# A change to a kernel

A Trainium2 kernel in Tile for eight cores. Each change is traced through the code before it is run; then its result is given, and at the end why.

## The inputs

From the reference program:

~~~python
D_MODEL = 2048
BATCH = 1
SEQ = 256
DEPTH = 1
CHUNK = 64
Q_BLOCK = 128
ATT_HEADS = 4
ATT_HEAD_DIM = 128
ATT_V_DIM = 2 * ATT_HEAD_DIM
ATT_WIDTH = ATT_HEADS * ATT_V_DIM
ROPE_THETA = 10000.0
CONV_CH = D_MODEL - ATT_WIDTH
CONV_WIDTH = 31
QK_COLS = ATT_HEADS * 2 * ATT_HEAD_DIM
IN_COLS = 2 * QK_COLS + ATT_WIDTH + 2 * CONV_CH
MIX_WIDTH = ATT_WIDTH + CONV_CH
FFN_HIDDEN = int(math.ceil(8 * D_MODEL / 3 / 256) * 256)
EPS = 1e-6
LN_EPS = 1e-5
kernel_name = "hybrid_diffattn_conformerconv_block"
_drawn_inputs = setup_float32
def setup_float32(seed: int = 0) -> dict:
    key = jax.random.key(0)
    ks = jax.random.split(key, 20)
    f32 = jnp.float32
    L = DEPTH
    d = ATT_HEAD_DIM
    nrm = lambda k, shape, s: jax.random.normal(k, shape, f32) * s
    return {
        "x": jax.random.normal(ks[0], (BATCH, SEQ, D_MODEL), f32),
        "norm1_g": 1.0 + nrm(ks[1], (L, D_MODEL), 0.02),
        "w_in": nrm(ks[2], (L, D_MODEL, IN_COLS), D_MODEL ** -0.5),
        "q_norm_g": 1.0 + nrm(ks[3], (L, d), 0.02),
        "k_norm_g": 1.0 + nrm(ks[4], (L, d), 0.02),
        "lambda_q1": nrm(ks[5], (L, d), 0.1),
        "lambda_k1": nrm(ks[6], (L, d), 0.1),
        "lambda_q2": nrm(ks[7], (L, d), 0.1),
        "lambda_k2": nrm(ks[8], (L, d), 0.1),
        "subln_g": 1.0 + nrm(ks[9], (L, ATT_V_DIM), 0.02),
        "conv_w": nrm(ks[10], (L, CONV_WIDTH, 1, CONV_CH), CONV_WIDTH ** -0.5),
        "conv_b": nrm(ks[11], (L, CONV_CH), 0.02),
        "conv_ln_g": 1.0 + nrm(ks[12], (L, CONV_CH), 0.02),
        "conv_ln_b": nrm(ks[13], (L, CONV_CH), 0.02),
        "w_out": nrm(ks[14], (L, MIX_WIDTH, D_MODEL), MIX_WIDTH ** -0.5),
        "norm2_g": 1.0 + nrm(ks[15], (L, D_MODEL), 0.02),
        "w_gate": nrm(ks[16], (L, D_MODEL, FFN_HIDDEN), D_MODEL ** -0.5),
        "w_up": nrm(ks[17], (L, D_MODEL, FFN_HIDDEN), D_MODEL ** -0.5),
        "w_down": nrm(ks[18], (L, FFN_HIDDEN, D_MODEL), FFN_HIDDEN ** -0.5),
    }
def setup_float32(seed=0):
    import zlib
    import numpy as np
    out = dict(_drawn_inputs(seed))
    spreads = {}
    factors = {'norm1_g': 2.857,
     'q_norm_g': 5.88,
     'k_norm_g': 5.66,
     'lambda_k2': 3.823,
     'subln_g': 5.333,
     'conv_b': 3.369,
     'conv_ln_g': 6.362,
     'conv_ln_b': 7.004,
     'norm2_g': 4.373}
    for name, (base, spread) in spreads.items():
        noise = np.random.default_rng([zlib.crc32(name.encode()), seed]).standard_normal(out[name].shape)
        drawn = base * np.exp(spread * noise) if base else spread * noise
        out[name] = __import__('jax').numpy.asarray(drawn.astype(out[name].dtype))
    for name, factor in factors.items():
        out[name] = (out[name] * factor).astype(out[name].dtype)
    return out
def setup_inputs():
    return {k: jnp.asarray(v).astype(jnp.bfloat16) for k, v in setup_float32(0).items()}
~~~

## The kernel

This version passes the check below.

~~~python
import numpy as np
import concourse.bass as bass
from concourse import mybir
BF = mybir.dt.bfloat16
F32 = mybir.dt.float32
ALU = mybir.AluOpType
ACTF = mybir.ActivationFunctionType
AX = mybir.AxisListType
S8 = ("core_a", "core_b", "hbm")
NT = 31
EPS = 1e-6
LN_EPS = 1e-5
def input_shard_spec():
    return {
        "conv_w": (None, None, None, S8),
        "conv_b": (None, S8),
        "conv_ln_g": (None, S8),
        "conv_ln_b": (None, S8),
        "w_out": (None, None, S8),
        "norm2_g": (None, S8),
        "w_gate": (None, None, S8),
        "w_up": (None, None, S8),
        "w_down": (None, S8, None),
    }
def _tables():
    d = 128
    inv = 10000.0 ** (-np.arange(0, d, 2, dtype=np.float32) / d)
    ang = np.arange(256, dtype=np.float32)[:, None] * inv[None, :].astype(np.float32)
    cos, sin = np.cos(ang), np.sin(ang)
    cs = np.concatenate([cos, sin], axis=1).astype(np.float32)
    eye = np.eye(128, dtype=np.float32)
    fold = np.concatenate([np.eye(64), np.eye(64)], axis=0).astype(np.float32)
    ab = np.zeros((128, 2), np.float32)
    ab[:64, 0] = 1.0
    ab[64:, 1] = -1.0
    f16 = np.zeros((128, 160), np.float32)
    f16[np.arange(128), 32 + np.arange(128) % 16] = 1.0
    blob = np.concatenate([eye, fold, ab], axis=1).astype(np.float32)
    mask = np.zeros((2, 128, 64), np.float32)
    mask[0, 0, :] = -1e30
    return cs, blob, mask.reshape(256, 64), eye, f16
def kernel(tc, ins, outs):
    nc = tc.nc
    cs_np, blob_np, mask_np, eye_np, f16_np = _tables()
    cs_d = nc.inline_tensor(cs_np, name="cs_tab")
    blob_d = nc.inline_tensor(blob_np, name="blob_tab")
    mask_d = nc.inline_tensor(mask_np, name="mask_tab")
    eye_d = nc.inline_tensor(eye_np, name="eye_tab")
    f16_d = nc.inline_tensor(f16_np, name="f16_tab")
    with (
        tc.sbuf_pool(name="sb", bufs=1) as sb,
        tc.sbuf_pool(name="wk", bufs=2) as wk,
        tc.psum_pool(name="ps", bufs=2) as ps,
    ):
        _body(tc, nc, ins, outs, sb, wk, ps, cs_d, blob_d, mask_d, eye_d, f16_d)
def _body(tc, nc, ins, outs, sb, wk, ps, cs_d, blob_d, mask_d, eye_d, f16_d):
    A = nc.scalar
    V = nc.vector
    G = nc.gpsimd
    T = nc.tensor
    x = ins["x"]
    ET = mybir.EngineType
    def pj(shape, dt=F32):
        return ps.tile(shape, dt, tag="pj", bufs=3, name="pj")
    def sm(shape, dt=F32):
        return ps.tile(shape, dt, tag="sm", bufs=3, name="sm")
    def tp(shape, dt=F32):
        return ps.tile(shape, dt, tag="tp", bufs=2, name="tp")
    def after(inst, other):
        tc.add_manual_dep(
            inst.ins,
            other.ins.name,
            mybir.DependencyInfo(mybir.DependencyClass.Sync, mybir.DependencyReason.DATA),
            reason="pace",
        )
    CH = [(h, c * 512, 512) for h in range(2) for c in range(4)][:-1] + [(1, 1536, 256), (1, 1792, 256)]
    lnR = [sb.tile([8, 256], F32, name=f"lnR{h}") for h in range(2)]
    rU = [sb.tile([128, 8, 128], BF, name=f"rU{h}") for h in range(2)]
    rA = [sb.tile([128, 8, 2, 64], BF, name=f"rA{h}") for h in range(2)]
    hgR = [sb.tile([128, 8, 2, 128], BF, name=f"hgR{h}") for h in range(2)]
    h2R = [sb.tile([8, 128], F32, name=f"h2R{h}") for h in range(2)]
    hres = sb.tile([48, 8, 256], F32, name="hres")
    eR = [sb.tile([128, n], BF, name=f"eR{i}") for i, (_, _, n) in enumerate(CH)]
    oR = [sb.tile([128, n], BF, name=f"oR{i}") for i, (_, _, n) in enumerate(CH)]
    recv = lnR + rU + rA + hgR + h2R + [hres] + eR + oR
    A.preload_act_table_set("natural_log_exp_and_others")
    pid = nc.sync.partition_id()
    par = pid % 2
    hd = pid // 2
    pidv = V.partition_id()
    parv = pidv % 2
    with tc.collective(
        replica_groups=[list(range(8))], shared_outs=[r[:] for r in recv], sems=len(recv) + 1
    ) as cc, tc.manual_schedule():
        sems = list(cc.sems)
        si = [0]
        def send(dst, src, **pat):
            s = sems[si[0]]
            si[0] += 1
            inc = cc.remote_dma_broadcast_einops(dst, src, remote_sem=s, **pat)
            cc.wait_inc(s, inc, acquire=[dst])
        def allgather(dst, src, pat):
            send(dst[:], src, repeat=pat)
        identb = sb.tile([128, 128], BF, name="identb")
        G.memset(identb[:], 0.0)
        G.affine_select(
            out=identb[:], in_=identb[:], compare_op=ALU.not_equal, fill=1.0, base=0, pattern=[[-1, 128]], channel_multiplier=1
        )
        onesb = sb.tile([128, 128], BF, name="onesb")
        onesf = sb.tile([128, 128], F32, name="onesf")
        V.memset(onesb[:], 1.0)
        V.memset(onesf[:], 1.0)
        onesm = sb.tile([8, 128], F32, name="onesm")
        V.memset(onesm[:], 1.0 / 1024)
        uT = sb.tile([128, 286], BF, name="uT")
        V.memset(uT[:, 0:30], 0.0)
        qTp = sb.tile([128, 2, 2, 128], F32, name="qTp")
        V.memset(qTp[:], 0.0)
        epsc = sb.tile([128, 2], F32, name="epsc")
        V.memset(epsc[:, 0:1], EPS)
        V.memset(epsc[:, 1:2], LN_EPS)
        e6 = epsc[:, 0:1]
        e5 = epsc[:, 1:2]
        act = sb.tile([128, 6, 256], BF, name="act")
        V.memset(act[64:128, 5, :], 0.0)
        w_in = ins["w_in"]
        xr = [sb.tile([128, 2048], BF, name=f"xr{h}", tag="x4", bufs=2) for h in range(2)]
        vt1 = sb.tile([16, 128], BF, name="vt1")
        vtA = sb.tile([34, 128], BF, name="vtA")
        vtB = sb.tile([8, 128], BF, name="vtB")
        blob = sb.tile([128, 194], F32, name="blob")
        f16 = sb.tile([128, 160], F32, name="f16")
        gqb = sb.tile([128, 128], BF, name="gqb")
        gkb = sb.tile([128, 128], BF, name="gkb")
        csk = sb.tile([128, 2, 128], F32, name="csk")
        csq = sb.tile([128, 128], F32, name="csq")
        sel = sb.tile([128, 64], F32, name="sel")
        maskf = sb.tile([128, 64], F32, name="maskf")
        xs = sb.tile([128, 2, 256], BF, name="xs")
        def wslice(k0, k1, off, n):
            return w_in[0, k0 * 128 : k1 * 128, bass.ds(off, n)].rearrange("(k p) n -> p k n", p=128)
        def w8(nm):
            return sb.tile([128, 16, 256], BF, name=nm, tag="w8", bufs=4)
        wgg = w8("wgg")
        wk_ = w8("wk_")
        wq = w8("wq")
        wv = w8("wv")
        def load_w(wt, off):
            r = []
            for kh in range(2):
                r.append(
                    nc.sync.dma_start(
                        out=wt[:, kh * 8 : kh * 8 + 8, :], in_=wslice(kh * 8, kh * 8 + 8, hd * 256 + off, 256)
                    )
                )
            return r
        sd = nc.sync.dma_start
        sd(out=vt1[:], in_=ins["norm1_g"][0, :].rearrange("(a b) -> a b", b=128))
        for hf in range(2):
            for c in range(2):
                sd(
                    out=xr[hf][:, c * 1024 : (c + 1) * 1024],
                    in_=x[0, hf * 128 : (hf + 1) * 128, c * 1024 : (c + 1) * 1024],
                )
        G.dma_start(out=vtA[0:31, :], in_=ins["conv_w"][0, :, 0, :])
        G.dma_start(out=vtA[31:32, :], in_=ins["conv_b"][:, :])
        G.dma_start(out=vtA[32:33, :], in_=ins["conv_ln_g"][:, :])
        G.dma_start(out=vtA[33:34, :], in_=ins["conv_ln_b"][:, :])
        for i, n in enumerate(("lambda_q1", "lambda_q2", "lambda_k1", "lambda_k2")):
            G.dma_start(out=vtB[4 + i : 5 + i, :], in_=ins[n][:, :])
        load_w(wk_, 1024)
        A.dma_start(out=gkb[:], in_=ins["k_norm_g"][0, :].partition_broadcast(128))
        A.dma_start(out=csk[:], in_=cs_d[:, :].rearrange("(h p) c -> p h c", p=128))
        A.dma_start(out=vtB[0:2, :], in_=ins["norm2_g"][0, :].rearrange("(a b) -> a b", b=128))
        A.dma_start(out=vtB[2:4, :], in_=ins["subln_g"][0, :].rearrange("(a b) -> a b", b=128))
        for q in range(2):
            sd(out=csq[q * 64 : q * 64 + 64, :], in_=cs_d[bass.ds(par * 64 + 128 * q, 64), :])
        sd(out=gqb[:], in_=ins["q_norm_g"][0, :].partition_broadcast(128))
        load_w(wq, 0)
        sd(out=sel[:], in_=eye_d[:, bass.ds(par * 64, 64)])
        sd(out=blob[:], in_=blob_d[:, :])
        for kh in range(2):
            for g in range(2):
                sd(
                    out=wgg[:, kh * 8 : kh * 8 + 8, g * 128 : g * 128 + 128],
                    in_=wslice(kh * 8, kh * 8 + 8, pid * 128 + (3072 + 1024 * g), 128),
                )
        sd(out=maskf[:], in_=mask_d[bass.ds(par * 128, 128), :])
        paced = load_w(wv, 2048)
        sd(out=f16[:], in_=f16_d[:, :])
        sd(out=xs[:], in_=x[0, :, bass.ds(pid * 256, 256)].rearrange("(h p) n -> p h n", p=128))
        def pace(i):
            if len(paced) >= 4:
                after(i, paced[-4])
            paced.append(i)
        wo = sb.tile([128, 16, 256], BF, name="wo")
        for q in (2, 3, 0, 1):
            pace(
                nc.sync.dma_start(
                    out=wo[:, q * 4 : q * 4 + 4, :],
                    in_=ins["w_out"][0, q * 512 : q * 512 + 512, :].rearrange("(k p) n -> p k n", p=128),
                )
            )
        xh = sb.tile([128, 16, 256], BF, name="xh", tag="x8", bufs=2)
        xl = sb.tile([128, 16, 256], BF, name="xl", tag="x8", bufs=2)
        wgu = {}
        GC = (0, 256, 448)
        def load_gu(gi):
            c0 = GC[gi]
            for g, n in enumerate(("w_gate", "w_up")):
                t = sb.tile([128, 16, 256], BF, name=f"wgu{gi}{g}", **({"tag": ("w8b", "x8")[gi - 1], "bufs": 2} if gi else {}))
                for q in range(4):
                    pace(
                        nc.sync.dma_start(
                            out=t[:, q * 4 : q * 4 + 4, :],
                            in_=ins[n][0, q * 512 : q * 512 + 512, c0 : c0 + 256].rearrange("(k p) n -> p k n", p=128),
                        )
                    )
                wgu[gi, g] = t
        wd = []
        wd2 = [None]
        def load_wd(js):
            for j in js:
                m = 64 if j == 5 else 128
                if j % 2 == 0:
                    wd2[0] = sb.tile([128, 2, 2048], BF, name=f"wd{j}", tag="w8", bufs=4)
                t = wd2[0][:, j % 2, :]
                for c in range(2):
                    pace(
                        nc.sync.dma_start(
                            out=t[0:m, c * 1024 : c * 1024 + 1024],
                            in_=ins["w_down"][0, j * 128 : j * 128 + m, c * 1024 : c * 1024 + 1024],
                        )
                    )
                wd.append(t)
        load_gu(0)
        identf = blob[:, 0:128]
        foldJ = blob[:, 128:192]
        g1p = sm([128, 16], BF)
        T.transpose(g1p[:], vt1[:], identb[0:16, 0:16])
        g1 = sb.tile([128, 16], F32, name="g1")
        V.tensor_copy(g1[:], g1p[:])
        ms1 = sb.tile([128, 2], F32, name="ms1")
        rs1 = sb.tile([128, 2], F32, name="rs1")
        epk = sb.tile([128, 2], F32, name="epk")
        def rows_of(hf):
            return slice(hf * 128, hf * 128 + 128)
        def xt_chunk(hf, c):
            rows = rows_of(hf)
            kb = slice(c * 4, c * 4 + 4)
            p = tp([128, 4, 128], BF)
            for i in range(4):
                T.transpose(p[:, i, :], xr[hf][:, (c * 4 + i) * 128 : (c * 4 + i + 1) * 128], identb[:])
            t = wk.tile([128, 4, 128], F32, name="xt", tag="xt", bufs=5)
            V.tensor_tensor(t[:], p[:], g1[:, kb].unsqueeze(2).to_broadcast([128, 4, 128]), op=ALU.mult)
            A.activation(xh[:, kb, rows], t[:], ACTF.Copy)
            return lambda e: e.tensor_tensor(xl[:, kb, rows], t[:], xh[:, kb, rows], op=ALU.subtract)
        dg = sb.tile([128, NT, 128], BF, name="dg")
        def msq(hf):
            junk = dg[:, 0:16, :].rearrange("p a b -> p (a b)")
            A.activation(junk, xr[hf][:], ACTF.Square, accum_out=ms1[:, hf : hf + 1])
            lns = wk.tile([128, 1], F32, name="lns", tag="lns")
            A.activation(lns[:], ms1[:, hf : hf + 1], ACTF.Ln, bias=e6, scale=1.0 / 2048)
            A.activation(rs1[:, hf : hf + 1], lns[:], ACTF.Exp, scale=-0.5)
        bg = []
        def fill(us):
            while bg and us > 0:
                try:
                    us -= next(bg[0])
                except StopIteration:
                    bg.pop(0)
        def drain(g):
            for _ in g:
                pass
        Ck = sb.tile([128, 2, 128], F32, name="Ck")
        Sk = sb.tile([128, 2, 128], F32, name="Sk")
        Cq = sb.tile([128, 128], F32, name="Cq")
        Sq = sb.tile([128, 128], F32, name="Sq")
        kT = sb.tile([128, 2, 256], F32, name="kT")
        vv = [sb.tile([128, 256], BF, name=f"vv{h}") for h in range(2)]
        pg = {}
        def g_gagg(hf):
            p = pj([128, 256])
            pg[hf] = p
            for kb in range(16):
                T.matmul(p[:], lhsT=xh[:, kb, rows_of(hf)], rhs=wgg[:, kb, :], start=kb == 0, stop=kb == 15)
                yield 0.134
        def normrope(p, ep, C, S):
            ss = wk.tile([128, 2], F32, name="ss", tag="ss")
            jk = wk.tile([128, 128], BF, name="jk", tag="jk")
            for c in range(2):
                A.activation(jk[:], p[:, c * 128 : c * 128 + 128], ACTF.Square, accum_out=ss[:, c : c + 1])
            rs = wk.tile([128, 2], F32, name="rsx", tag="rsx")
            A.activation(rs[:], ss[:], ACTF.Ln, bias=ep, scale=1.0 / 128)
            A.activation(rs[:], rs[:], ACTF.Exp, scale=-0.5)
            pv = p[:].rearrange("p (c d) -> p c d", c=2)
            t1 = wk.tile([128, 2, 128], F32, name="t1", tag="t1")
            t2 = wk.tile([128, 2, 128], F32, name="t2", tag="t2")
            V.tensor_tensor(t1[:], pv, C.unsqueeze(1).to_broadcast([128, 2, 128]), op=ALU.mult)
            V.tensor_tensor(t2[:, :, 0:64], pv[:, :, 64:128], S[:, 0:64].unsqueeze(1).to_broadcast([128, 2, 64]), op=ALU.mult)
            V.tensor_tensor(t2[:, :, 64:128], pv[:, :, 0:64], S[:, 64:128].unsqueeze(1).to_broadcast([128, 2, 64]), op=ALU.mult)
            V.tensor_tensor(t1[:], t1[:], t2[:], op=ALU.add)
            V.tensor_tensor(t1[:], t1[:], rs[:].unsqueeze(2).to_broadcast([128, 2, 128]), op=ALU.mult)
            return t1
        tr = {}
        def g_k(hf):
            p = pj([128, 256])
            for i in range(32):
                kb = i % 16
                xx = xh[:, kb, rows_of(hf)] if i < 16 else xl[:, kb, rows_of(hf)]
                T.matmul(p[:], lhsT=xx, rhs=wk_[:, kb, :], start=i == 0, stop=i == 31)
                yield 0.134
            tr["k", hf] = normrope(p, epk[:, hf : hf + 1], Ck[:, hf, :], Sk[:, hf, :])
        def k_T(hf):
            pt = sm([128, 2, 128])
            for c in range(2):
                T.transpose(pt[:, c, :], tr["k", hf][:, c, :], identf)
            V.tensor_copy(kT[:, :, rows_of(hf)], pt[:])
        def g_q():
            p = pj([128, 256])
            for i in range(32):
                kb = i % 16
                xx = xqh[:, kb, :] if i < 16 else xql[:, kb, :]
                T.matmul(p[:], lhsT=xx, rhs=wq[:, kb, :], start=i == 0, stop=i == 31)
                yield 0.134
            tr["q"] = normrope(p, epq[:], Cq[:], Sq[:])
        def q_T():
            pt = sm([128, 2, 128])
            for c in range(2):
                T.transpose(pt[:, c, :], tr["q"][:, c, :], identf)
            for c in range(2):
                V.tensor_copy(qTp[:, c, :, c * 64 : c * 64 + 64], pt[:, c, :].rearrange("p (h q) -> p h q", h=2))
        def g_v(hf):
            p = pj([128, 256])
            for kb in range(16):
                T.matmul(p[:], lhsT=xh[:, kb, rows_of(hf)], rhs=wv[:, kb, :], start=kb == 0, stop=kb == 15)
                yield 0.134
            A.activation(vv[hf][:], p[:], ACTF.Copy, scale=rs1[:, hf : hf + 1])
        us_ = {}
        def sig(dst, z):
            A.activation(dst, z, ACTF.Exp, scale=-1.0)
            A.activation(dst, dst, ACTF.Ln, bias=1.0)
            A.activation(dst, dst, ACTF.Exp, scale=-1.0)
        def u_z(hf):
            z = wk.tile([128, 128], F32, name="z", tag="ta")
            V.tensor_scalar(z[:], pg[hf][:, 128:256], rs1[:, hf : hf + 1], -80.0, op0=ALU.mult, op1=ALU.max)
            e = wk.tile([128, 128], F32, name="ez", tag="ge")
            us_[hf] = (z, e)
        def u_s(hf):
            z, e = us_[hf]
            sig(e[:], z[:])
        def u_m(hf):
            u = wk.tile([128, 128], BF, name="u", tag="u")
            V.scalar_tensor_tensor(
                u[:], pg[hf][:, 0:128], rs1[:, hf : hf + 1], us_[hf][1][:], op0=ALU.mult, op1=ALU.mult
            )
            us_[hf] = u
        def u_T(hf):
            pt = sm([128, 128], BF)
            T.transpose(pt[:], us_[hf][:], identb[:])
            A.activation(uT[:, 30 + hf * 128 : 158 + hf * 128], pt[:], ACTF.Copy)
        yst_ = {}
        def g_conv(hf):
            py = tp([128, 128])
            for t in range(NT):
                T.matmul(
                    py[:], lhsT=dg[:, t, :], rhs=uT[:, hf * 128 + t : hf * 128 + t + 128], start=t == 0, stop=t == NT - 1
                )
                yield 0.066
            yst = wk.tile([128, 2, 128], F32, name="yst", tag="yst")
            A.activation(yst[:, 0, :], py[:], ACTF.Identity, bias=cbc)
            A.activation(yst[:, 1, :], py[:], ACTF.Square, bias=cbc)
            yst_[hf] = yst
        def conv_stat(hf):
            pst = sm([128, 256])
            T.matmul(pst[:], lhsT=onesf[:], rhs=yst_[hf][:].rearrange("p a b -> p (a b)"), start=True, stop=True)
            st = wk.tile([1, 256], F32, name="st", tag="t2")
            V.tensor_copy(st[:], pst[0:1, :])
            allgather(lnR[hf], st[:], "R p f -> S (R p) f")
        ln_ = {}
        def ln_a(hf):
            pt = sm([128, 256])
            T.matmul(pt[:], lhsT=onesm[0:8, :], rhs=lnR[hf][:], start=True, stop=True)
            m2 = wk.tile([128, 128], F32, name="lnm2", tag="lnm2")
            A.activation(m2[:], pt[:, 0:128], ACTF.Square)
            yc = wk.tile([128, 128], F32, name="yc", tag="yc")
            V.tensor_tensor(yc[:], yst_[hf][:, 0, :], pt[:, 0:128], op=ALU.subtract)
            var = wk.tile([128, 128], F32, name="lnv", tag="lnv")
            V.tensor_tensor(var[:], pt[:, 128:256], m2[:], op=ALU.subtract)
            V.tensor_scalar(var[:], var[:], 0.0, None, op0=ALU.max)
            A.activation(var[:], var[:], ACTF.Ln, bias=e5)
            A.activation(var[:], var[:], ACTF.Exp, scale=-0.5)
            ln_[hf] = (yc, var)
        def ln_b(hf):
            yc, var = ln_[hf]
            V.scalar_tensor_tensor(yc[:], yc[:], lngc, var[:], op0=ALU.mult, op1=ALU.mult)
            V.tensor_scalar(yc[:], yc[:], lnbc, -80.0, op0=ALU.add, op1=ALU.max)
            e = wk.tile([128, 128], F32, name="lne", tag="lne")
            ln_[hf] = (yc, e)
        def ln_c(hf):
            yc, e = ln_[hf]
            sig(e[:], yc[:])
        def ln_d(hf):
            yc, e = ln_[hf]
            us = wk.tile([128, 128], BF, name="us", tag="us")
            V.tensor_tensor(us[:], yc[:], e[:], op=ALU.mult)
            allgather(rU[hf], us[:], "R p f -> S p R f")
        at_ = {}
        def att_S(hf):
            kN = hf * 128 + 128
            s = sm([128, 256])
            for c in range(2):
                T.matmul(s[:, 0:kN], lhsT=qTp[:, c, hf, :], rhs=kT[:, c, 0:kN], start=c == 0, stop=False)
            T.matmul(s[:, kN - 64 : kN], lhsT=onesb[:], rhs=maskb[:], start=False, stop=True)
            mx = wk.tile([128, 1], F32, name="mx", tag="mx")
            V.reduce_max(mx[:], s[:, 0:kN], axis=AX.X, negate=True)
            e = wk.tile([128, 256], BF, name="e", tag="e")
            l = wk.tile([128, 1], F32, name="l", tag="l")
            A.activation(e[:, 0:kN], s[:, 0:kN], ACTF.Exp, bias=mx[:], accum_out=l[:])
            V.reciprocal(l[:], l[:])
            jr = wk.tile([128, 64], BF, name="jr", tag="jr")
            V.tensor_scalar(jr[:], foldJ, l[:], coef[:], op0=ALU.mult, op1=ALU.mult)
            at_[hf] = (e, jr)
        def att_P(hf):
            e, jr = at_[hf]
            nb = hf + 1
            pw = sm([128, 2, 64])
            for b in range(nb):
                T.matmul(pw[:, b, :], lhsT=e[:, b * 128 : b * 128 + 128], rhs=jr[:], start=True, stop=True)
            wT = wk.tile([128, 2, 64], BF, name="wT", tag="wT")
            V.tensor_copy(wT[:, 0:nb, :], pw[:, 0:nb, :])
            at_[hf] = wT
        def att_V(hf):
            wT = at_[hf]
            nb = hf + 1
            pa = sm([128, 2, 64])
            for eb in range(2):
                for b in range(nb):
                    T.matmul(
                        pa[:, eb, :], lhsT=vv[b][:, eb * 128 : eb * 128 + 128], rhs=wT[:, b, :], start=b == 0, stop=b == nb - 1
                    )
            sq = wk.tile([128, 2, 64], BF, name="sqa", tag="sqa")
            A.activation(sq[:], pa[:], ACTF.Square)
            at_[hf] = (pa, sq)
        def att_N(hf):
            pa, sq = at_[hf]
            pss = sm([128, 64])
            for eb in range(2):
                T.matmul(pss[:], lhsT=onesb[:], rhs=sq[:, eb, :], start=eb == 0, stop=eb == 1)
            ra = wk.tile([128, 64], F32, name="ra", tag="ra")
            A.activation(ra[:], pss[:], ACTF.Ln, bias=e6, scale=1.0 / 256)
            A.activation(ra[:], ra[:], ACTF.Exp, scale=-0.5)
            at = wk.tile([128, 2, 64], BF, name="at", tag="at")
            for eb in range(2):
                V.scalar_tensor_tensor(
                    at[:, eb, :], pa[:, eb, :], subg[:, eb : eb + 1], ra[:], op0=ALU.mult, op1=ALU.mult
                )
            allgather(rA[hf], at[:], "R p e q -> S p R e q")
        hs = sb.tile([128, 2, 256], F32, name="hs")
        rs2 = sb.tile([128, 256], F32, name="rs2")
        sq2_ = {}
        def g_c(hf):
            hg = wk.tile([128, 2, 128], BF, name="hg", tag="hg")
            for cb in range(2):
                cols = slice(cb * 128, cb * 128 + 128)
                pc = pj([128, 128])
                T.matmul(pc[:], lhsT=xs[:, hf, cols], rhs=identb[:], start=True, stop=False)
                for h in range(4):
                    for eb in range(2):
                        T.matmul(
                            pc[:].rearrange("p (i q) -> p i q", i=2),
                            lhsT=wo[:, h * 2 + eb, cols],
                            rhs=rA[hf][:, 2 * h : 2 * h + 2, eb, :],
                            start=False,
                            stop=False,
                        )
                        yield 0.066
                for r in range(8):
                    T.matmul(pc[:], lhsT=wo[:, 8 + r, cols], rhs=rU[hf][:, r, :], start=False, stop=r == 7)
                    yield 0.066
                A.activation(hg[:, cb, :], pc[:], ACTF.Copy, scale=g2c[:, cb : cb + 1])
                V.tensor_copy(hs[:, cb, rows_of(hf)], pc[:])
            allgather(hgR[hf], hg[:], "R p c q -> S p R c q")
            sq = wk.tile([128, 2, 128], BF, name="sqh", tag="sqh")
            A.activation(sq[:], hs[:, :, rows_of(hf)], ACTF.Square)
            sq2_[hf] = sq
        def c_stat(hf):
            p2 = sm([128, 128])
            for cb in range(2):
                T.matmul(p2[:], lhsT=onesb[:], rhs=sq2_[hf][:, cb, :], start=cb == 0, stop=cb == 1)
            st = wk.tile([1, 128], F32, name="st2", tag="st2")
            V.tensor_copy(st[:], p2[0:1, :])
            allgather(h2R[hf], st[:], "R p f -> S (R p) f")
        def c_res(hf):
            ph = sm([128, 256])
            for cb in range(2):
                T.transpose(ph[:, cb * 128 : cb * 128 + 128], hs[:, cb, rows_of(hf)], identf)
            hT = wk.tile([128, 256], F32, name="hT", tag="t1")
            V.tensor_copy(hT[:], ph[:])
            send(hres[hf * 32 : hf * 32 + 16], hT[:], rearrange="R (S a) f -> S a R f")
        def rs2_stage(hf):
            p3 = sm([128, 128])
            T.matmul(p3[:], lhsT=onesf[0:8, :], rhs=h2R[hf][:], start=True, stop=True)
            lt = wk.tile([128, 128], F32, name="lt", tag="lt")
            A.activation(lt[:], p3[:], ACTF.Ln, bias=e6, scale=1.0 / 2048)
            A.activation(rs2[:, rows_of(hf)], lt[:], ACTF.Exp, scale=-0.5)
        def glu(dst, pgate, pup, rsg, rsu, m):
            ta = wk.tile([128, 128], F32, name="ta", tag="ta")
            V.tensor_tensor(ta[0:m], pgate, rsg, op=ALU.mult)
            tb = wk.tile([128, 128], F32, name="tb", tag="tb")
            V.tensor_tensor(tb[0:m], pup, rsu, op=ALU.mult)
            V.tensor_scalar(ta[0:m], ta[0:m], -80.0, None, op0=ALU.max)
            e = wk.tile([128, 128], F32, name="ge", tag="ge")
            sig(e[0:m], ta[0:m])
            V.tensor_tensor(tb[0:m], tb[0:m], ta[0:m], op=ALU.mult)
            V.tensor_tensor(dst, tb[0:m], e[0:m], op=ALU.mult)
        dp_ = {}
        def g_d(j, hf):
            p = pj([128, 2, 128])
            dp_[j, hf] = p
            for g in range(1 if j == 5 else 2):
                for kb in range(16):
                    if j == 5:
                        w = m5[:, kb, :]
                    else:
                        o = j * 128 - GC[j // 2]
                        w = wgu[j // 2, g][:, kb, o : o + 128]
                    T.matmul(p[:, g, :], lhsT=w, rhs=hgR[hf][:, kb // 2, kb % 2, :], start=kb == 0, stop=kb == 15)
                    yield 0.066
        def d_glu(j, hf):
            rw = rows_of(hf)
            p = dp_[j, hf]
            if j == 5:
                glu(act[0:64, 5, rw], p[0:64, 0, :], p[64:128, 0, :], rs2[0:64, rw], rs2[64:128, rw], 64)
            else:
                glu(act[:, j, rw], p[:, 0, :], p[:, 1, :], rs2[:, rw], rs2[:, rw], 128)
        def d_block(j, hf):
            drain(g_d(j, hf))
            d_glu(j, hf)
        def e_chunk(i):
            hf, c0, n = CH[i]
            po = pj([128, 512])
            for j in range(6):
                T.matmul(po[:, 0:n], lhsT=act[:, j, rows_of(hf)], rhs=wd[j][:, c0 : c0 + n], start=j == 0, stop=j == 5)
            ep = wk.tile([128, 512], BF, name="ep", tag="t2")
            V.tensor_copy(ep[:, 0 : n // 2], po[:, 0 : n // 2])
            A.activation(ep[:, n // 2 : n], po[:, n // 2 : n], ACTF.Copy)
            send(eR[i][:], ep[:, 0:n], rearrange="R (S a) f -> S (R a) f")
        def e_fold(i):
            hf, c0, n = CH[i]
            b = hf * 32
            pf = sm([128, 512])
            T.matmul(pf[:, 0:n], lhsT=fW[:, 32 - b : 160 - b], rhs=eR[i][:], start=True, stop=True)
            ob = wk.tile([48, 512], BF, name="ob", tag="yst")
            V.tensor_tensor(
                ob[b : b + 16, 0:n],
                pf[b : b + 16, 0:n],
                hres[b : b + 16].rearrange("a r f -> a (r f)")[:, c0 : c0 + n],
                op=ALU.add,
            )
            send(oR[i][:], ob[b : b + 16, 0:n], repeat="R a f -> S (R a) f")
            nc.sync.dma_start(out=outs[0][0, hf * 128 : hf * 128 + 128, c0 : c0 + n], in_=oR[i][:])
        def rope_tab(C, S, cs, g, e):
            e.tensor_tensor(C[:, 0:64], cs[:, 0:64], g[:, 0:64], op=ALU.mult)
            e.tensor_tensor(C[:, 64:128], cs[:, 0:64], g[:, 64:128], op=ALU.mult)
            e.tensor_tensor(S[:, 64:128], cs[:, 64:128], g[:, 0:64], op=ALU.mult)
            e.tensor_tensor(S[:, 0:64], cs[:, 64:128], g[:, 64:128], op=ALU.mult)
            e.tensor_scalar(S[:, 0:64], S[:, 0:64], -1.0, 0.0, op0=ALU.mult, op1=ALU.add)
        def diag(e, t):
            if e is A:
                A.activation(dg[:, t, :], identb[:], ACTF.Copy, scale=vc[:, t : t + 1])
            else:
                e.tensor_scalar(dg[:, t, :], identb[:], vc[:, t : t + 1], 0.0, op0=ALU.mult, op1=ALU.add)
        lo = {}
        for c in range(4):
            lo[0, c] = xt_chunk(0, c)
            lo[0, c](G)
        for c in range(4):
            lo[1, c] = xt_chunk(1, c)
        msq(0)
        msq(1)
        v2p = sm([128, 42], BF)
        T.transpose(v2p[:, 0:34], vtA[:], identb[0:34, 0:34])
        bg.append(g_k(0))
        fill(1.2)
        T.transpose(v2p[:, 34:42], vtB[:], identb[0:8, 0:8])
        for hf in range(2):
            rope_tab(Ck[:, hf, :], Sk[:, hf, :], csk[:, hf, :], gkb, G)
        gqs = sb.tile([128, 128], F32, name="gqs")
        G.tensor_scalar(gqs[:], gqb[:], 128.0**-0.5, 0.0, op0=ALU.mult, op1=ALU.add)
        rope_tab(Cq, Sq, csq, gqs, G)
        xq = sb.tile([128, 2, 16, 128], BF, name="xq", tag="w8b", bufs=2)
        xqh, xql = xq[:, 0], xq[:, 1]
        def own_rows(dst, src):
            for hf in range(2):
                V.tensor_copy(dst[:, :, hf * 64 : hf * 64 + 64], src[:, :, bass.ds(parv * 64 + 128 * hf, 64)])
        for c in range(4):
            lo[1, c](V)
        own_rows(xqh, xh)
        own_rows(xql, xl)
        vc = sb.tile([128, 42], F32, name="vc")
        V.tensor_copy(vc[:], v2p[:])
        cbc = vc[:, 31:32]
        lngc = vc[:, 32:33]
        lnbc = vc[:, 33:34]
        g2c = vc[:, 34:36]
        subg = sb.tile([128, 2], F32, name="subg")
        V.tensor_scalar(subg[:], vc[:, 36:38], 1.0 - (0.8 - 0.6), None, op0=ALU.mult)
        lamp = sb.tile([128, 2], F32, name="lamp")
        V.tensor_tensor(lamp[:], vc[:, 38:40], vc[:, 40:42], op=ALU.mult)
        V.tensor_scalar(epk[:], ms1[:], EPS / 2048, EPS * EPS, op0=ALU.mult, op1=ALU.add)
        for t in range(14, 31):
            diag(G, t)
        fill(9)
        bg.append(g_q())
        fill(2.2)
        epq = sb.tile([128, 1], F32, name="epq")
        pe = sm([128, 3])
        for hf in range(2):
            T.matmul(pe[hf * 64 : hf * 64 + 64, 0:1], lhsT=sel[:], rhs=epk[:, hf : hf + 1], start=True, stop=True)
        V.tensor_copy(epq[:], pe[:, 0:1])
        lps = sm([128, 2])
        T.matmul(lps[:], lhsT=onesf[:], rhs=lamp[:], start=True, stop=True)
        lam2 = sb.tile([128, 2], F32, name="lam2")
        A.activation(lam2[:], lps[:], ACTF.Exp)
        coef = sb.tile([128, 1], F32, name="coef")
        lam = sb.tile([128, 1], F32, name="lam")
        V.scalar_tensor_tensor(lam[:], lam2[:, 0:1], 0.8 - 0.6, lam2[:, 1:2], op0=ALU.add, op1=ALU.subtract)
        V.scalar_tensor_tensor(coef[:], lam[:], blob[:, 193:194], blob[:, 192:193], op0=ALU.mult, op1=ALU.add)
        for t in range(0, 6):
            diag(V, t)
        fill(9)
        bg.append(g_k(1))
        fill(0.6)
        k_T(0)
        fill(1.5)
        q_T()
        for t in range(6, 12):
            diag(V, t)
        for t in range(12, 14):
            diag(A, t)
        maskb = sb.tile([128, 64], BF, name="maskb")
        G.tensor_copy(maskb[:], maskf[:])
        fill(0.5)
        att_S(0)
        bg.insert(0, g_gagg(0))
        fill(1.2)
        att_P(0)
        fill(0.95)
        u_z(0)
        u_s(0)
        u_m(0)
        fill(9)
        u_T(0)
        bg.append(g_v(0))
        fill(0.4)
        load_gu(1)
        drain(g_conv(0))
        fill(0.7)
        conv_stat(0)
        fill(9)
        bg.append(g_gagg(1))
        fill(0.5)
        att_V(0)
        fill(0.4)
        att_N(0)
        fill(0.3)
        k_T(1)
        fill(0.4)
        ln_a(0)
        fill(9)
        u_z(1)
        att_S(1)
        ln_b(0)
        ln_c(0)
        u_s(1)
        ln_d(0)
        u_m(1)
        bg.append(g_v(1))
        fill(1.5)
        att_P(1)
        fill(9)
        load_gu(2)
        load_wd((0, 1, 2, 3, 4, 5))
        m5 = sb.tile([128, 16, 128], BF, name="m5", tag="x4", bufs=2)
        u_T(1)
        bg.append(g_conv(1))
        fill(0.2)
        att_V(1)
        fill(0.3)
        att_N(1)
        fill(0.1)
        drain(g_c(0))
        fill(0.6)
        c_stat(0)
        c_res(0)
        fill(9)
        bg.append(g_d(0, 0))
        fill(0.7)
        conv_stat(1)
        rs2_stage(0)
        fill(9)
        d_glu(0, 0)
        bg.append(g_d(1, 0))
        fill(1.0)
        ln_a(1)
        fill(9)
        ln_b(1)
        ln_c(1)
        ln_d(1)
        d_glu(1, 0)
        fW = sb.tile([128, 160], BF, name="fW")
        G.tensor_copy(fW[:], f16[:])
        d_block(2, 0)
        d_block(3, 0)
        drain(g_c(1))
        for g in range(2):
            G.tensor_copy(m5[:, :, g * 64 : g * 64 + 64], wgu[2, g][:, :, 192:256])
        G.memset(wd[5][64:128, :], 0.0)
        bg.append(g_d(4, 0))
        fill(1.1)
        c_stat(1)
        c_res(1)
        fill(9)
        d_glu(4, 0)
        d_block(5, 0)
        rs2_stage(1)
        for j in range(6):
            d_block(j, 1)
        n = len(CH)
        for i in range(n):
            e_chunk(i)
            if i >= 2:
                e_fold(i - 2)
        e_fold(n - 2)
        e_fold(n - 1)
~~~

## The check

Each version is built for the chip and then run in the instruction-level simulator with its race detector on. The run must end, and the outputs must be finite and agree with the reference within bounds. A version can fail by a data race, a semaphore race, a deadlock, NaN or inf, wrong values, a read of memory that it has not written, or a refusal by the build. The simulator fills memory that was never written with NaN and refuses most reads of bytes that still belong to an earlier tile. Tile gives a tile its slot at its first write; tiles of one tag take their slots in the order in which the code first writes them, while other ready work may be reordered; a deadlock over slots is found when the kernel is built.

## Change 1, to the kernel above

~~~diff
--- before.py
+++ after.py
@@ -190,8 +190,9 @@
         sd(out=f16[:], in_=f16_d[:, :])
         sd(out=xs[:], in_=x[0, :, bass.ds(pid * 256, 256)].rearrange("(h p) n -> p h n", p=128))
         def pace(i):
-            if len(paced) >= 4:
-                after(i, paced[-4])
+            w = 4 if len(paced) < 12 else 3
+            if len(paced) >= w:
+                after(i, paced[-w])
             paced.append(i)
         wo = sb.tile([128, 16, 256], BF, name="wo")
         for q in (2, 3, 0, 1):
@@ -269,6 +270,8 @@
                     us -= next(bg[0])
                 except StopIteration:
                     bg.pop(0)
+        def fin():
+            drain(bg.pop(0))
         def drain(g):
             for _ in g:
                 pass
@@ -310,6 +313,11 @@
                 xx = xh[:, kb, rows_of(hf)] if i < 16 else xl[:, kb, rows_of(hf)]
                 T.matmul(p[:], lhsT=xx, rhs=wk_[:, kb, :], start=i == 0, stop=i == 31)
                 yield 0.134
+            if hf == 0:
+                k_rope(hf, p)
+            else:
+                tr["kp"] = p
+        def k_rope(hf, p):
             tr["k", hf] = normrope(p, epk[:, hf : hf + 1], Ck[:, hf, :], Sk[:, hf, :])
         def k_T(hf):
             pt = sm([128, 2, 128])
@@ -412,6 +420,10 @@
             for c in range(2):
                 T.matmul(s[:, 0:kN], lhsT=qTp[:, c, hf, :], rhs=kT[:, c, 0:kN], start=c == 0, stop=False)
             T.matmul(s[:, kN - 64 : kN], lhsT=onesb[:], rhs=maskb[:], start=False, stop=True)
+            at_[hf] = s
+        def att_E(hf):
+            kN = hf * 128 + 128
+            s = at_[hf]
             mx = wk.tile([128, 1], F32, name="mx", tag="mx")
             V.reduce_max(mx[:], s[:, 0:kN], axis=AX.X, negate=True)
             e = wk.tile([128, 256], BF, name="e", tag="e")
@@ -609,7 +621,7 @@
         lamp = sb.tile([128, 2], F32, name="lamp")
         V.tensor_tensor(lamp[:], vc[:, 38:40], vc[:, 40:42], op=ALU.mult)
         V.tensor_scalar(epk[:], ms1[:], EPS / 2048, EPS * EPS, op0=ALU.mult, op1=ALU.add)
-        for t in range(14, 31):
+        for t in range(11, 31):
             diag(G, t)
         fill(9)
         bg.append(g_q())
@@ -627,102 +639,102 @@
         lam = sb.tile([128, 1], F32, name="lam")
         V.scalar_tensor_tensor(lam[:], lam2[:, 0:1], 0.8 - 0.6, lam2[:, 1:2], op0=ALU.add, op1=ALU.subtract)
         V.scalar_tensor_tensor(coef[:], lam[:], blob[:, 193:194], blob[:, 192:193], op0=ALU.mult, op1=ALU.add)
+        for t in range(6, 11):
+            diag(A, t)
         for t in range(0, 6):
             diag(V, t)
+        maskb = sb.tile([128, 64], BF, name="maskb")
         fill(9)
+        drain(g_gagg(0))
+        G.tensor_copy(maskb[:], maskf[:])
         bg.append(g_k(1))
         fill(0.6)
         k_T(0)
-        fill(1.5)
-        q_T()
-        for t in range(6, 12):
-            diag(V, t)
-        for t in range(12, 14):
-            diag(A, t)
-        maskb = sb.tile([128, 64], BF, name="maskb")
-        G.tensor_copy(maskb[:], maskf[:])
-        fill(0.5)
-        att_S(0)
-        bg.insert(0, g_gagg(0))
-        fill(1.2)
-        att_P(0)
-        fill(0.95)
+        fill(0.3)
         u_z(0)
         u_s(0)
+        q_T()
         u_m(0)
-        fill(9)
+        fill(0.4)
+        att_S(0)
         u_T(0)
-        bg.append(g_v(0))
+        att_E(0)
         fill(0.4)
         load_gu(1)
-        drain(g_conv(0))
-        fill(0.7)
+        bg.insert(0, g_conv(0))
+        fill(1.5)
+        att_P(0)
+        fin()
+        bg.insert(0, g_v(0))
+        fill(0.8)
         conv_stat(0)
-        fill(9)
-        bg.append(g_gagg(1))
-        fill(0.5)
+        fin()
+        bg.insert(0, g_gagg(1))
+        fill(0.3)
         att_V(0)
-        fill(0.4)
+        fill(0.2)
+        ln_a(0)
+        fill(0.2)
         att_N(0)
-        fill(0.3)
-        k_T(1)
-        fill(0.4)
-        ln_a(0)
-        fill(9)
-        u_z(1)
-        att_S(1)
         ln_b(0)
         ln_c(0)
+        fin()
+        ln_d(0)
+        u_z(1)
         u_s(1)
-        ln_d(0)
         u_m(1)
+        fill(9)
+        k_rope(1, tr["kp"])
+        u_T(1)
+        drain(g_c(0))
+        bg.append(g_conv(1))
+        fill(0.8)
+        c_stat(0)
+        c_res(0)
+        fill(9)
         bg.append(g_v(1))
-        fill(1.5)
-        att_P(1)
+        fill(0.5)
+        k_T(1)
+        fill(0.3)
+        conv_stat(1)
+        att_S(1)
+        att_E(1)
         fill(9)
         load_gu(2)
         load_wd((0, 1, 2, 3, 4, 5))
         m5 = sb.tile([128, 16, 128], BF, name="m5", tag="x4", bufs=2)
-        u_T(1)
-        bg.append(g_conv(1))
-        fill(0.2)
+        bg.append(g_d(0, 0))
+        fill(0.3)
+        att_P(1)
+        fill(0.3)
         att_V(1)
-        fill(0.3)
+        rs2_stage(0)
+        fill(0.4)
         att_N(1)
-        fill(0.1)
-        drain(g_c(0))
-        fill(0.6)
-        c_stat(0)
-        c_res(0)
-        fill(9)
-        bg.append(g_d(0, 0))
-        fill(0.7)
-        conv_stat(1)
-        rs2_stage(0)
         fill(9)
         d_glu(0, 0)
         bg.append(g_d(1, 0))
-        fill(1.0)
+        fill(0.3)
         ln_a(1)
-        fill(9)
         ln_b(1)
         ln_c(1)
+        fill(9)
         ln_d(1)
         d_glu(1, 0)
         fW = sb.tile([128, 160], BF, name="fW")
         G.tensor_copy(fW[:], f16[:])
         d_block(2, 0)
-        d_block(3, 0)
         drain(g_c(1))
         for g in range(2):
             G.tensor_copy(m5[:, :, g * 64 : g * 64 + 64], wgu[2, g][:, :, 192:256])
         G.memset(wd[5][64:128, :], 0.0)
-        bg.append(g_d(4, 0))
+        bg.append(g_d(3, 0))
         fill(1.1)
         c_stat(1)
         c_res(1)
         fill(9)
-        d_glu(4, 0)
+        d_glu(3, 0)
+        d_block(4, 0)
         d_block(5, 0)
         rs2_stage(1)
         for j in range(6):
~~~

### Trace

1. Hunks, in order.
 - `pace`: the window becomes 3 once `paced` holds 12 entries; affects sync-queue DMA dependencies.
 - `fin()`: drains `bg.pop(0)`.
 - `g_k`: for half 1 the PSUM tile is parked in `tr["kp"]`; `k_rope` holds the `normrope` call (tags ss, jk, rsx, t1, t2; PSUM tag pj).
 - `att_S` is split: `at_[hf] = s` (tag sm), then `att_E` reads it.
 - `diag` shares: G takes 11–30, A 6–10, V 0–5; buffer `dg`.
 - Main sequence reordered: `g_gagg(0)`, `u_*`, `g_conv`, `g_v`, `ln_*`, `g_c(0)`, `k_T(1)`, `att_*(1)`, `g_d(3,0)`, `g_d(4,0)`, and so the order of sends.

2. `pace`. `paced` starts with the two DMAs of `load_w(wv, 2048)`. At lengths 2 and 3 nothing is added; at 4 the dependency is `paced[-4]`, index 0; at 11 it is index 7; at 12 it is `paced[-3]`, index 9. The last calls likewise name an entry already on the list. Every edge points to an earlier DMA of the same queue, so no cycle arises, and the window only gets tighter.

3. Do the `fin()` calls pop the intended generator? A `fill` that exhausted the front one would leave the wrong entry at index 0.
 - Before the first: `g_k(1)` has run 5+3+3+3 = 14 of 32 steps. `g_conv(0)` is inserted, and `fill(1.5)` at 0.066 runs 23 of 31. `fin()` pops the convolution, whose tail sets `yst_[0]`.
 - Second: `g_v(0)`, `fill(0.8)` at 0.134 runs 6 of 16; popped, writing `vv[0]`.
 - Third: `g_gagg(1)`, fills 0.3, 0.2, 0.2 run 3+2+2 = 7 of 16; popped.
 The list then holds only `g_k(1)`, 18 steps left (2.4), and `fill(9)` runs to StopIteration, which executes `tr["kp"] = p`. `k_rope(1, tr["kp"])` is the next line.

4. Names and moved reads, writer before reader.
 - `tr["q"]` comes from the end of `g_q`: `fill(2.2)` runs 17 of 32 steps, so its tail, which reads `epq[:]`, is emitted in the later `fill(9)`, after `V.tensor_copy(epq[:], pe[:, 0:1])`. `q_T()` follows.
 - `pg[0]` is made by `drain(g_gagg(0))`, before `u_z(0)`.
 - `maskb` is written by `G.tensor_copy(maskb[:], maskf[:])` before `att_S(0)`.
 - `coef` precedes `att_E(0)`; `kT` half 0 precedes `att_S(0)`; `k_T(1)` precedes `att_S(1)`.
 - `vv[0]` precedes `att_V(0)`. `g_v(1)` ends in the `fill(9)` before `load_gu(2)`, ahead of `att_V(1)`.
 - `at_[hf]` passes through s, (e, jr), wT, (pa, sq) in the order S, E, P, V, N for both halves. `ln_[0]` goes a, b, c, d.

5. `dg`: the ranges 11–30, 6–10 and 0–5 cover all 31 taps once. `msq` puts junk into `dg[:, 0:16, :]`, and G now also writes 11–13 of that region. Could the junk land after a diagonal? Both `msq` calls are traced before every `diag`, and Tile tracks write-after-write on the tile across engines, as it already must for taps 14 and 15. `diag(A, t)` uses the Copy activation with a per-partition scale, legal for ScalarE. `g_conv(0)` is traced after all of them.

6. `uT`: `g_conv(0)` reads up to column 30+127 = 157; `u_T(0)` wrote 30–157 and the memset 0–29. `g_conv(1)` reads 128–285 after `u_T(1)`. No unwritten column is read.

7. Tag pj, three banks, in first-write order: k0, q, gagg0, k1, v0, gagg1, c0a, c0b, v1, d0, d1, d2, and so on. The suspicion is the longer life of k1, which stays open across v0 and gagg1.
 - k1 needs a bank: k0 was read by its `normrope` earlier.
 - v0 takes that of q, read in `g_q`'s tail.
 - gagg1 takes that of gagg0, last read by `u_m(0)`, which is traced earlier.
 - c0a and c0b come after `k_rope(1)`, `vv[0]`'s copy and `u_m(1)`, so no live tile blocks them.
 Three tiles are live at the peak. Each wait is on an instruction traced earlier, so no cycle forms here. The accumulation of k1 is interrupted by groups in other banks only, so their start flags do not clear its bits; the Trainium skill's PSUM page confines such a clear to one bank.

8. Tag sm, three banks: k_T0, q_T, s0, uT0, pw0, pst0, pa0, lnA0, pss0, uT1, c_stat0, c_res0, kT1, pst1, s1, pw1, pa1, p3, pss1, lnA1. s0 lives across `u_T(0)` only, and `att_E(0)` reads it before pw0 and pst0. pa0 lives across lnA0 and pss0, three in all; pss0 takes a bank whose reader, the pst0 copy, came before. pa1 with p3 and pss1 is the same shape. tag tp: conv tiles come after every `xt` chunk. Closed.

9. Two-slot work tags. t1: k0, q, k1, hT0, hT1. k1 follows `k_T(0)`; hT0 follows `q_T()` although it precedes `k_T(1)`, and it needs q's slot, not k1's. hT1 needs k1's, read by `k_T(1)` before. t2: k0, q, st0, k1, st1, then ep. st0 reuses k0's, k1 q's, and st1 takes st0's, a send source already sent and consumed by `ln_a(0)` at that point. yst: `ln_a(0)` precedes `g_conv(1)`. ta and ge: the u_z uses finish before the first `glu`.

10. Large tags. x8: `load_gu(2)` needs `xh` and `xl` released; the last readers, `g_v(1)` and `g_k(1)`, are drained before it. w8b: `load_gu(1)` needs `xq`, last read by `g_q`. w8: `load_wd` follows the last use of `wgg`, `wk_`, `wq`, `wv`. x4: `m5` reuses `xr`, finished long before. No new tile adds space.

11. Sends. There are 11 single-purpose buffers plus 9 `eR` and 9 `oR`, 29, and `hres` is sent twice: 30 sends for `len(recv) + 1` = 30 semaphores. Each send keeps its own semaphore, and all cores trace one order. `rA[0]` and `rU[0]` are sent before `g_c(0)`; `rA[1]` and `rU[1]` before `g_c(1)`; `lnR` before each `ln_a`; `h2R[0]` before `rs2_stage(0)`. The engine that issues a send is not printed, but no read precedes its send.

12. Tail. `rs2_stage(0)` precedes `d_glu(0, 0)`. `m5` is copied from `wgu[2, g]` before `d_block(5, 0)`; blocks 3 and 4 use groups 1 and 2, with offsets 3*128-256 = 128 and 4*128-448 = 64, both inside 256 columns. All six blocks are still computed for half 0, and half 1 follows.

13. Weighing. No fault is found. The riskiest new access is the late read of k1's PSUM tile through `tr["kp"]`, with three pj banks busy; the line `k_rope(1, tr["kp"])`, placed before `drain(g_c(0))`, closes it. The arithmetic is unaltered. The forecast is that the version passes.

Verdict before the run: it passes the check (chance of passing: 90 in 100).

### Result

The version passed the check.

## Why change 1 passed

A near version read memory that it had not written, or went out of bounds:

~~~text
concourse.bass_interp.WorkerFailure: Worker process crashed during simulation: 1 (exit code 1), 2 (exit code 1), 3 (exit code 1), 4 (exit code 1), 5 (exit code 1), 6 (exit code 1), 7 (exit code 1), 8 (exit code 1)
Worker 1 raised RuntimeError: Attempt to read data for sbuf tensor vv0_245 (id: 76) accessed memory that's uninitialized
(The other workers' errors are in this exception's `raised`, and on stderr.)
~~~

From that version to this one:

~~~diff
--- before.py
+++ after.py
@@ -271,4 +271,6 @@
                 except StopIteration:
                     bg.pop(0)
+        def fin():
+            drain(bg.pop(0))
         def drain(g):
             for _ in g:
@@ -663,9 +665,9 @@
         fill(1.5)
         att_P(0)
-        fill(0.55)
+        fin()
         bg.insert(0, g_v(0))
         fill(0.8)
         conv_stat(0)
-        fill(1.3)
+        fin()
         bg.insert(0, g_gagg(1))
         fill(0.3)
@@ -677,5 +679,5 @@
         ln_b(0)
         ln_c(0)
-        fill(1.42)
+        fin()
         ln_d(0)
         u_z(1)
~~~

The change could most easily have broken where generators are interleaved: code after a generator's last `yield` is emitted only on one further `next`. In `g_v(0)` that tail is `A.activation(vv[hf][:], p[:], ACTF.Copy, scale=rs1[:, hf : hf + 1])`, the only writer of `vv[0]`, and `att_V(0)` reads it. Here `fill(0.8)` runs 6 of the 16 yields, and `fin()`, that is `drain(bg.pop(0))`, runs the other 10 and the tail before `bg.insert(0, g_gagg(1))`.

In the near version `fill(1.3)` stood there. Ten steps of 0.134 make 1.34, so the budget went below zero exactly at the sixteenth yield. All matmuls were emitted, but StopIteration never came. `g_gagg(1)` was then put in front, `fill(0.3)` ran 3 of its steps, and `att_V(0)` was traced with `vv[0]` unwritten. The message names exactly that tile: `vv0_245` is uninitialized.

The other two replaced fills did finish their generators: `fill(0.55)` gave the convolution its last 8 yields and its tail, and `fill(1.42)` finished `g_gagg(1)`, with the `vv[0]` tail only after that, too late.

The deciding rule comes from the code: `fill` stops on its budget, `drain` on StopIteration. The message confirms the effect.

On a chip. No chip run of this version is shown, and a pass in the simulator leaves that open.

The trace in hindsight. Step 3 decided it: it counts 6 of 16 and closes with "popped, writing `vv[0]`", which the near version did not reach before `att_V(0)`.

Step 7 is false in "Three tiles are live at the peak": in traced order at most two pj tiles still await a traced read, namely k1 with one of gagg0, v0 or gagg1. Step 13 repeats it as "three pj banks busy".

Step 13 also names `tr["kp"]` as the riskiest access, whereas the near run failed on `vv[0]`. Step 11 leaves the engine that issues a send open; the pass does not show which engine it is, only that no fault came of it in the simulator. The other counts, among them 30 sends for 30 semaphores, hold on recount.

To carry over. When generators are advanced by a time budget, check that the budget reaches StopIteration and not just the last yield before anything reads what the generator's tail writes, above all where another generator is then inserted in front.
